# A change to a kernel

A Trainium2 kernel in raw Bass. Each change is traced through the code before it is run; then its result is given, and at the end why.

## The inputs

From the reference program:

~~~python
D_MODEL = 1024
BATCH = 1
SEQ = 256
DEPTH = 2
CHUNK = 64
LOOKBACK_CHUNKS = 8
BAND = (LOOKBACK_CHUNKS + 1) * CHUNK
N_MIXERS = 2
N_HEADS = 16
HEAD_DIM = D_MODEL // N_HEADS
MAX_REL = 128
N_REL = 2 * MAX_REL + 1
SSM_GROUP = 16
SSM_GROUPS = D_MODEL // SSM_GROUP
SSM_STATE = 64
DT_MIN = 1e-3
DT_MAX = 1e-1
N_EXPERT_GROUPS = 4
EXPERTS_PER_GROUP = 8
N_EXPERTS = N_EXPERT_GROUPS * EXPERTS_PER_GROUP
TOP_K = 2
D_EXPERT = D_MODEL // 4
RMS_EPS = 1e-6
NEG_BIG = -1e30
kernel_name = "interleaved_chunkattn_s5_hiermoe"
_drawn_inputs = setup_inputs
def setup_inputs(seed: int = 0) -> dict:
    key = jax.random.key(seed)
    ks = jax.random.split(key, 24)
    n_attn = (DEPTH + 1) // 2
    n_ssm = DEPTH // 2
    D, F = D_MODEL, D_EXPERT
    nrm = jax.random.normal
    f32 = jnp.float32
    log_step = jax.random.uniform(ks[5], (n_ssm, SSM_GROUPS), f32,
                                  float(np.log(DT_MIN)), float(np.log(DT_MAX)))
    lam_im_base = jnp.pi * jnp.arange(SSM_STATE, dtype=f32)
    return {
        "x": nrm(ks[0], (BATCH, SEQ, D), f32),
        "norm_mix": 1.0 + 0.02 * nrm(ks[1], (DEPTH, D), f32),
        "norm_ffn": 1.0 + 0.02 * nrm(ks[2], (DEPTH, D), f32),
        "norm_final": 1.0 + 0.02 * nrm(ks[3], (D,), f32),
        "attn_w_qkv": nrm(ks[4], (n_attn, D, 3 * D), f32) * D ** -0.5,
        "attn_w_o": nrm(ks[6], (n_attn, D, D), f32) * D ** -0.5,
        "attn_rel_bias": 0.1 * nrm(ks[7], (n_attn, N_HEADS, N_REL), f32),
        "ssm_lambda_re": -0.5 + 0.01 * nrm(ks[8], (n_ssm, SSM_GROUPS, SSM_STATE), f32),
        "ssm_lambda_im": lam_im_base + 0.01 * nrm(ks[9], (n_ssm, SSM_GROUPS, SSM_STATE), f32),
        "ssm_log_step": log_step,
        "ssm_b_re": nrm(ks[10], (n_ssm, SSM_GROUPS, SSM_STATE, SSM_GROUP), f32) * (2 * SSM_GROUP) ** -0.5,
        "ssm_b_im": nrm(ks[11], (n_ssm, SSM_GROUPS, SSM_STATE, SSM_GROUP), f32) * (2 * SSM_GROUP) ** -0.5,
        "ssm_c_re": nrm(ks[12], (n_ssm, SSM_GROUPS, SSM_GROUP, SSM_STATE), f32) * SSM_STATE ** -0.5,
        "ssm_c_im": nrm(ks[13], (n_ssm, SSM_GROUPS, SSM_GROUP, SSM_STATE), f32) * SSM_STATE ** -0.5,
        "ssm_d": nrm(ks[14], (n_ssm, D), f32),
        "ssm_w_out": nrm(ks[15], (n_ssm, D, 2 * D), f32) * D ** -0.5,
        "moe_w_group_router": nrm(ks[16], (DEPTH, D, N_EXPERT_GROUPS), f32) * D ** -0.5,
        "moe_b_group_router": 0.01 * nrm(ks[17], (DEPTH, N_EXPERT_GROUPS), f32),
        "moe_w_expert_router": nrm(ks[18], (DEPTH, N_EXPERT_GROUPS, D, EXPERTS_PER_GROUP), f32) * D ** -0.5,
        "moe_b_expert_router": 0.01 * nrm(ks[19], (DEPTH, N_EXPERT_GROUPS, EXPERTS_PER_GROUP), f32),
        "moe_w_gate": nrm(ks[20], (DEPTH, N_EXPERTS, D, F), f32) * D ** -0.5,
        "moe_w_up": nrm(ks[21], (DEPTH, N_EXPERTS, D, F), f32) * D ** -0.5,
        "moe_w_down": nrm(ks[22], (DEPTH, N_EXPERTS, F, D), f32) * F ** -0.5,
    }
def setup_inputs(seed=0):
    import zlib
    import numpy as np
    out = dict(_drawn_inputs(seed))
    spreads = {}
    factors = {}
    for name, (base, spread) in spreads.items():
        noise = np.random.default_rng([zlib.crc32(name.encode()), seed]).standard_normal(out[name].shape)
        drawn = base * np.exp(spread * noise) if base else spread * noise
        out[name] = __import__('jax').numpy.asarray(drawn.astype(out[name].dtype))
    for name, factor in factors.items():
        out[name] = (out[name] * factor).astype(out[name].dtype)
    return out
~~~

## The kernel

This version passes the check below. Parts that the changes do not touch are left out, as marked.

~~~python
from contextlib import ExitStack
import numpy as np
import concourse.bass as bass
from concourse import mybir
F32 = mybir.dt.float32
I32 = mybir.dt.int32
ALU = mybir.AluOpType
ACT = mybir.ActivationFunctionType
AX = mybir.AxisListType
P = 128
D = 1024
T = 256
TT = T // P
KT = D // P
H, HD = 16, 64
# ... lines 16 to 19 left out
G, GC, NS = 64, 16, 64
ST = G * NS // P
Q = 8
NK = T // Q
BLK = 4
GJ = G // BLK
JP = GJ // 2
LAGS = Q + 1
EG, EPG = 4, 8
E = EG * EPG
# ... lines 30 to 34 left out
OCT = 2 * ROUND
QS = OCT * CAP
NO = E // OCT
# ... lines 38 to 43 left out
RING = 4
# ... lines 45 to 49 left out
MAT = D * F // P
GU = 2 * MAT
GUB, HTB, DNB = 4, 7, 5
LEAD = (Q - 1) * GC
NT = Q
SPREAD = (6, 4, 2, 0)
TOE_COPIES = 6
REGROUP = (4, 5, 7, 0)
# ... lines 58 to 64 stand in the diff
        base = (nc.sbuf_base + 63) // 64 * 64
        where = [base]
# ... lines 67 to 71 left out
        def sem(name):
            return ctx.enter_context(nc.semaphore(name))
# ... lines 74 to 89 left out
        before = fixed("before", [P, P])
# ... lines 91 to 149 left out
        bbar = at("bbar", [P, 2, ST, GC], 17952)
# ... lines 151 to 153 left out
        lags = bbar[:].rearrange("p a s c -> p (a s c)")
        wbt = over("wbt", [P, 8, 2, Q, GC], xnT_at)
        stage = over("stage", [P, 4, 512], xnT_at)
        tmp = over("tmp", [P, 1024], normw_at)
        dsk = over("dsk", [P, JP, 2, GC], lam_at)
        turned = at("turned", [P, 4, 512], 15904)
# ... lines 160 to 180 left out
        ps = ctx.enter_context(nc.psum_tensor("ps", [P, 8, 512], F32))
# ... lines 182 to 197 left out
        const_turned, const_evac = sem("const_turned"), sem("const_evac")
        wb_stored, wb_loaded = sem("wb_stored"), sem("wb_loaded")
# ... lines 200 to 205 stand in the diff
            sem(n) for n in ("z_used", "xk_ready", "y_done", "gelu_done", "yT_turned", "yT_evac"))
        s_done, nmax_ready, exp_done, p_ready, pt_done, pt_evac_a = (
# ... lines 208 to 216 left out
        class MoeSems:
            def __init__(self, tag):
# ... lines 219 to 223 left out
                self.gslot_ready = sem(f"gslot_ready_{tag}")
                self.first_done = unwatched if tag.startswith("more") else sem(f"first_done_{tag}")
                self.gu_done = sem(f"gu_done_{tag}")
                self.silu_done = sem(f"silu_done_{tag}")
                self.hid_ready = sem(f"hid_ready_{tag}")
                self.hT_done = sem(f"hT_done_{tag}")
                self.hT_evac = sem(f"hT_evac_{tag}")
# ... lines 231 to 234 left out
                self.x_added = sem(f"x_added_{tag}")
# ... lines 236 to 238 left out
        spill = MoeSems("spill")
# ... lines 240 to 245 left out
        class Pass:
            def __init__(self, S, n, rounds=2, tiles=ROUND, layer=None, octet=None, buf=0):
                self.S, self.n, self.rounds, self.tiles, self.layer = S, n, rounds, tiles, layer
                self.octet, self.spill = octet, tiles == 1
                self.k = rounds * n
                self.units = 1 if self.spill else 4
                self.rows = P
                self.xg = xg_o if self.spill else xg
                self.pick = pick_o if self.spill else pick
# ... lines 255 to 263 stand in the diff
            octs = [Pass(main, NO * layer + j, layer=layer, octet=j, buf=j % 2) for j in range(NO)]
            return octs[:2] + [Pass(spill, layer, rounds=1, tiles=1, layer=layer)] + octs[2:]
        def gate_early(p):
            return p.layer == 1 and p.octet == 0
        def group_of(octet):
            return (octet + 1) % NO
        def ahead_slots(full, layer, turn):
            return 1 + layer + 2 * (full is slot_full) if turn == 1 else 0
        def landed(full, layer, s, turn):
            loads = sum(2 * NO - (s < ahead_slots(full, i, 1)) for i in range(layer))
            loads += turn + 1 - (turn >= 1 and s < ahead_slots(full, layer, 1))
# ... lines 275 to 280 stand in the diff
        class Chain:
            def __init__(self, eng, s, start=0):
# ... lines 283 to 288 left out
        def _(sp):
# ... lines 290 to 342 left out
            def gate_up(layer, e, s, half, full, rows=slice(0, MAT)):
                src = (wg, wu)[half][:, bass.ds(E * layer + e, 1), rows].rearrange("p o n -> p (o n)")
                sp.dma_start(ring[:, s, half * MAT + rows.start:half * MAT + rows.stop], src).then_inc(full, 16)
# ... lines 346 to 348 left out
            def experts(layer):
# ... lines 350 to 371 left out
                def load_behind(turn):
# ... lines 373 to 378 left out
                    sp.wait_ge(S.gu_done, k0 + turn + 1)
                    for at in ups[held:]:
                        rows = slice(MAT // 2, MAT) if at == (1, 1 + layer) else slice(0, MAT)
                        gate_up(layer, expert[at], at[1], 1, second_full[at[1]], rows)
                    if held:
                        sp.wait_ge(spill.gu_done, layer + 1)
# ... lines 385 to 387 left out
                    if turn == 2 * NO - 2 and layer == 0:
                        sp.wait_ge(main.gath_done, 4 * NO)
# ... lines 390 to 417 left out
            def load_ahead(layer):
                e = E * layer + OCT * group_of(0) + ROUND
                for half, w in enumerate((wg, wu)):
                    sp.dma_start(ahead_gu[layer][:, half * MAT:(half + 1) * MAT], w[:, e, :]).then_inc(ahead_full, 16)
                sp.dma_start(ahead_d[layer][:], wd[:, e, :]).then_inc(ahead_full, 16)
                if layer:
                    for half, w in enumerate((wg, wu)):
                        sp.dma_start(ahead_gu_next[:, half * MAT:(half + 1) * MAT], w[:, e + 1, :]).then_inc(ahead_full, 16)
            def other_windows(layer):
                most = sp.value_load(count_i[0:1, layer:layer + 1], min_val=0, max_val=T)
                R = more[layer]
                with sp.If(most > CAP):
                    sp.wait_ge(main.down_done, (2 * NO + 1) * (layer + 1))
                    with sp.Fori(0, WINDOWS - 1) as w:
                        with sp.Fori(0, NO) as it:
                            for r in range(2):
                                sp.wait_ge(R.ring_passed, 2 * NO * w + 2 * it + r + 1)
# ... lines 435 to 438 left out
                    sp.wait_ge(R.down_done, 2 * NO * (WINDOWS - 1))
# ... lines 440 to 452 left out
            def load_regrouped():
                sp.wait_ge(ms_ready, 1)
                sp.wait_ge(tr_done, 4)
                rows = a["x"][0].rearrange("(k r u) d -> r k u d", r=BLK, u=TT)
                for r in range(BLK):
                    sp.dma_start(x[NK * r:NK * (r + 1)], rows[r]).then_inc(x_loaded, 16)
# ... lines 459 to 473 left out
            sp.wait_ge(main.gu_done, 2 * NO)
            sp.wait_ge(wb_stored, 48)
# ... lines 476 to 501 left out
        def _(pool):
# ... lines 503 to 508 left out
            def weigh_rows(layer):
                dst, last = (xn, xw)[layer], 2 * RING * (layer + 1)
# ... lines 511 to 516 left out
                pool.wait_ge(mix_added, last - 2)
                weighed(1, slice(0, late))
                pool.wait_ge(mix_added, last - 1)
                weighed(0, slice(0, P)).then_inc(rows_ready, 1)
                pool.wait_ge(mix_added, last)
# ... lines 522 to 601 left out
            def chunk_outputs(pairs):
                pool.wait_ge(const_evac, 2)
                for i in pairs:
                    if i == 1:
                        pool.wait_ge(main.down_done, 2)
                    if i == 2:
                        pool.wait_ge(main.gu_done, 2)
                    lags = slice(2 * i + 1, 2 * i + 3)
                    t = tmp[:].rearrange("p (l s c) -> p l s c", l=2, c=GC)
                    cr, ci = (wC[:, 0, r].unsqueeze(1).to_broadcast([P, 2, ST, GC]) for r in range(2))
                    ar, ai = (apw[:, r, lags].unsqueeze(3).to_broadcast([P, 2, ST, GC]) for r in range(2))
                    pc(G_.tensor_tensor(wC[:, lags, 0], cr, ar, ALU.mult))
                    pc(G_.tensor_tensor(t, ci, ai, ALU.mult))
                    pc(G_.tensor_tensor(wC[:, lags, 0], wC[:, lags, 0], t, ALU.add))
                    pc(G_.tensor_tensor(wC[:, lags, 1], ci, ar, ALU.mult))
                    pc(G_.tensor_tensor(t, cr, ai, ALU.mult))
                    ins = G_.tensor_tensor(wC[:, lags, 1], wC[:, lags, 1], t, ALU.subtract)
                    pc(ins)
# ... lines 620 to 623 left out
            def chunk_inputs(i):
                mine = slice(8 * i, 8 * (i + 1))
                t = tmp[:].rearrange("p (s m c) -> p s m c", s=8, c=GC)
                br, bi = (bbar[:, r, mine].unsqueeze(2).to_broadcast([P, 8, Q, GC]) for r in range(2))
                ar, ai = (apw[:, r, 0:Q, mine].rearrange("p l s -> p s l").unsqueeze(3).to_broadcast([P, 8, Q, GC])
                          for r in range(2))
                pc(G_.tensor_tensor(wbt[:, :, 0], br, ar, ALU.mult))
                pc(G_.tensor_tensor(t, bi, ai, ALU.mult))
                pc(G_.tensor_tensor(wbt[:, :, 0], wbt[:, :, 0], t, ALU.subtract))
                pc(G_.tensor_tensor(wbt[:, :, 1], br, ai, ALU.mult))
                pc(G_.tensor_tensor(t, bi, ar, ALU.mult))
                pool.wait_ge(raw_loaded, 16 * (1 + i))
                pc(G_.tensor_tensor(dsk[:].rearrange("p j a c -> p (j a) c"), dsk[:].rearrange("p j a c -> p (j a) c"),
                                    ident[:, 0:GC].unsqueeze(1).to_broadcast([P, GJ, GC]), ALU.mult))
# ... lines 638 to 643 stand in the diff
            wc, ws, u1, u2, u3, d8 = (sc[:, j, :] for j in range(6))
            def square():
# ... lines 646 to 650 left out
            def steps():
                def turned(ap):
                    return ap.rearrange("p (b j) -> p j b", b=BLK)
                pc(G_.tensor_copy(wc.rearrange("p (j b) -> p j b", b=BLK), turned(par[:, 3, :])))
                pc(G_.tensor_copy(ws.rearrange("p (j b) -> p j b", b=BLK), turned(par[:, 4, :])))
                pc(G_.tensor_copy(d8.rearrange("p (j b) -> p j b", b=BLK), turned(par[:, 2, :])))
                for i in range(3):
                    square()
                    if i < 2:
                        pc(G_.tensor_tensor(d8, d8, d8, ALU.mult))
                G_.tensor_tensor(d8, d8, d8, ALU.mult).then_inc(tables_ready, 1)
            def tables(sizes):
                co, si = (t[:].rearrange("p j b k -> p (j b) k") for t in (cosT, sinT))
                if sizes[0] == 1:
                    pool.wait_ge(main.gu_done, 2)
                    pc(G_.memset(co[:, :, 0:1], 1.0))
                    pc(G_.memset(si[:, :, 0:1], 0.0))
                for m in sizes:
                    t = t_tmp[:, 0:ST * m].rearrange("p (s m) -> p s m", m=m)
                    wcb = wc.unsqueeze(2).to_broadcast([P, ST, m])
                    wsb = ws.unsqueeze(2).to_broadcast([P, ST, m])
                    c0, s0 = co[:, :, 0:m], si[:, :, 0:m]
                    c1, s1 = co[:, :, m:2 * m], si[:, :, m:2 * m]
                    pc(G_.tensor_tensor(c1, c0, wcb, ALU.mult))
                    pc(G_.tensor_tensor(s1, s0, wcb, ALU.mult))
                    pc(G_.tensor_tensor(t, s0, wsb, ALU.mult))
                    pc(G_.tensor_tensor(c1, c1, t, ALU.subtract))
                    pc(G_.tensor_tensor(t, c0, wsb, ALU.mult))
                    pc(G_.tensor_tensor(s1, s1, t, ALU.add))
                    square()
                if 2 * sizes[-1] == NK:
                    G_.tensor_copy(u1, wc).then_inc(tables_ready, 1)
# ... lines 683 to 700 left out
            load_skip(0)
            discrete_inputs()
# ... lines 703 to 719 stand in the diff
            G_.memset(decayT[:, :, :, 0:1], 0.0).then_inc(tables_ready, 1)
            pool.wait_ge(rows_ready, 3)
            for l in (5, 3, 1):
                G_.memset(toe(l, slice(0, GC * (Q - 1 - l))), 0.0)
# ... lines 724 to 730 left out
            pool.wait_ge(main.x_added, 4 * (2 * NO - 1) + 2)
# ... lines 732 to 734 left out
        def _(act):
# ... lines 736 to 739 left out
            def square_rows():
                act.wait_ge(main.x_added, 4 * (2 * NO - 1) + 2)
                for tt in range(TT):
                    nc.scalar.activation(xn[:, tt, 512:D], x[:, tt, 0:512], ACT.Square, accum_out=small[:, 7, tt:tt + 1])
                act.wait_ge(main.x_added, 4 * (2 * NO - 1) + 3)
# ... lines 745 to 783 left out
            def evac_pT(hp):
                act.wait_ge(pt_done, hp + 1)
                nc.scalar.copy(pT[:], ps[:, 5:7, 0:3 * P]).then_inc(pt_evac_a, 1)
            def evac_o(hp):
                act.wait_ge(o_done, hp + 1)
                rows = ps[:, 7, 0:T].rearrange("p (t q) -> p t q", t=TT)[:, :, ::-1].rearrange("p t (k r u) -> p u r t k", r=BLK, u=TT)
# ... lines 790 to 812 left out
            def take_gathered(p, us):
                for u in us:
                    if u < p.units:
# ... lines 816 to 819 left out
                        else:
                            nc.scalar.copy(xg[:, 2 * u:2 * u + 2, :], ps[:, DNB + u % 2, :].rearrange("p (c s) -> p c s", c=2))\
                              .then_inc(p.S.xg_evac, 1)
            def take_first(p):
                for u in range(4):
                    r, half = divmod(u, 2)
                    act.wait_ge(p.S.gath_done, 4 * p.n + u + 1)
                    nc.scalar.copy(xg[:, 4 * half:4 * half + 4, P * r:P * (r + 1)],
                                   ps[:, DNB + u % 2, :].rearrange("p (c s) -> p c s", c=4)).then_inc(p.S.xg_evac, 1)
                act.wait_ge(p.S.turn_done, p.n + 1)
                nc.scalar.copy(p.pickT[:], ps[:, 0, :].rearrange("p (r t) -> p r t", r=p.rounds)).then_inc(p.S.pt_evac, 1)
            def take_turned(p):
# ... lines 832 to 854 stand in the diff
                    early = r == p.rounds - 1 and gate_early(p)
                    if after and r == p.rounds - 1:
                        take_gathered(after, (0, 1))
# ... lines 858 to 863 stand in the diff
                            act.wait_ge(after.S.gu_done, after.k + 1)
                            nc.scalar.activation(sg[:, 0, 0:F // ROUND], ps[:, GUB, 0:F // ROUND], ACT.Silu)\
# ... lines 866 to 875 stand in the diff
                        act.wait_ge(disc_ready, 5)
                    if p.spill:
                        for h in (0, 1):
                            part = slice(CAP * h, CAP * (h + 1))
                            ins = nc.scalar.activation(y_sb[part, r, 256 * h:256 * (h + 1)], ps[part, DNB, 0:256], ACT.Copy,
                                                       scale=gslot_o[part, 0:1])
                        ins.then_inc(S.yh_done, 1)
                    else:
                        nc.scalar.activation(y_sb[:, r, 0:512], ps[:, DNB, :], ACT.Copy,
                                             scale=p.gslot[:, r:r + 1]).then_inc(S.yh_done, 1)
                if after and not early:
# ... lines 887 to 890 left out
            def layer_moe(layer):
                nc.scalar.activation(sg[:, 0, 0:1], ones[:, 0:1], ACT.Sqrt)
                for g in range(4):
                    tt, half = divmod(g, 2)
# ... lines 895 to 912 left out
                with act.If(most > CAP):
# ... lines 914 to 918 left out
                    act.wait_ge(more[layer].x_added, 4 + 4 * NO * (WINDOWS - 1))
# ... lines 920 to 926 left out
            def take_outputs(h):
                dst = yT[:].rearrange("p (b f) (u r k) -> p f r u b k", f=2, u=TT, r=BLK)[:, h]
                for b in range(2):
                    act.wait_ge(yT_turned, 2 * h + b + 1)
                    src = ps[:, BANK[4 + 2 * h + b], :].rearrange("p (r u b k) -> p r u b k", r=2, u=TT, b=BLK)
                    for r in range(2):
                        ins = nc.scalar.copy(dst[:, 2 * b + r], src[:, r])
                    ins.then_inc(yT_evac, 1)
            layer_moe(0)
            def copy_down(l):
                down = GC * (Q - 1 - l)
                step = P if l == 7 else 64 if l == 3 else 32
                for r0 in range(0, P - down, step):
                    nc.scalar.copy(toe(l, slice(r0 + down, r0 + down + step)), lags[r0:r0 + step]).then_inc(u_evac_a, 1)
# ... lines 941 to 947 stand in the diff
            norm_root(2)
            def take_spread(some):
                for i in some:
                    act.wait_ge(toe_done, i + 1)
                    nc.scalar.copy(toe(SPREAD[i // 2])[:, 512 * (i % 2):512 * (i % 2 + 1)], ps[:, BANK[4 + i % 4], :]).then_inc(u_evac_a, 1)
# ... lines 953 to 955 left out
            for h in range(2):
                act.wait_ge(in_done, 2 * h + 1)
                nc.scalar.copy(s_in[:, 4 * h:4 * h + 2].rearrange("p j r a s -> p (j r a s)"), ps[:, BANK[4 + 2 * h], :])\
# ... lines 959 to 975 left out
        def _(dve):
# ... lines 977 to 1213 left out
            def take_gslot(p):
                dve.wait_ge(p.S.turn_done, p.n + 1)
                if p.spill:
                    V.tensor_copy(gslot_o[:], ps[:, HTB, 256:257]).then_inc(p.S.gslot_ready, 1)
                    return
                for h in range(ROUND):
                    part = slice(CAP * h, CAP * (h + 1))
                    V.tensor_copy(gslot[part, :], ps[part, HTB, 256 + h:256 + h + OCT + ROUND + 1:OCT + ROUND]).then_inc(p.S.gslot_ready, 1)
            def add_combined(p, units):
                order = (0, 2, 1, 3) if p.closes(p.rounds - 1) else range(4)
                for u in units:
# ... lines 1225 to 1230 left out
                    V.tensor_tensor(xs, xs, add, ALU.add).then_inc(p.S.x_added, 1)
            def hidden(p, r, wide):
                dve.wait_ge(p.S.silu_done, p.k + r + 1)
                V.tensor_tensor(hid[:, r, 0:wide], sg[:, r, 0:wide], ps[:, GUB, wide:2 * wide], ALU.mult).then_inc(p.S.hid_ready, 1)
            def moe_dve(p, after, next_pick=None):
                S = p.S
# ... lines 1237 to 1254 stand in the diff
                        add_combined(p, (0, 2))
                    dve.wait_ge(S.down_done, p.downs(r) + p.closes(r))
                    if r == 1 and (p.layer, p.octet) == (0, 0):
                        dve.wait_ge(disc_ready, 5)
                    if p.spill:
                        for h in (2, 3):
                            part = slice(CAP * h, CAP * (h + 1))
                            ins = V.tensor_scalar(y_sb[part, r, 256 * h:256 * (h + 1)], ps[part, DNB, 0:256], gslot_o[part, 0:1],
# ... lines 1263 to 1274 left out
                dve.wait_ge(S.x_added, S.x0 + 4 * p.n + 4)
            def place_factors():
                dve.wait_ge(main.gath_done, 4 * NO)
# ... lines 1278 to 1283 left out
            def take_constants():
                dve.wait_ge(const_turned, 2)
                V.tensor_copy(par[:], ps[:, HTB, 0:5 * ST].rearrange("p (j s) -> p j s", j=5)).then_inc(const_evac, 1)
                dve.wait_ge(const_turned, 3)
                for r in range(2):
                    for half in range(2):
                        for g2 in range(2):
                            part = slice(NS * g2, NS * (g2 + 1))
                            src = ps[part, 2 * r + half, :].rearrange("p (s g c) -> p s g c", g=2, c=GC)[:, :, g2, :]
                            rows = slice(16 * half, 16 * (half + 1))
                            if r == 0:
                                ins = V.tensor_copy(wC[part, 0, 0, rows], src)
# ... lines 1296 to 1316 stand in the diff
                passes = layer_passes(layer)
                routing(layer, passes[0], group_of(0))
# ... lines 1319 to 1321 left out
                for p, after in zip(passes, passes[1:] + [None]):
                    later = [q for q in passes if not (p.spill or q.spill) and q.octet == p.octet + 1]
                    moe_dve(p, after, later[0] if later else None)
                with dve.If(most > CAP):
# ... lines 1326 to 1328 left out
                    dve.sem_inc(W.x_added, 4)
# ... lines 1330 to 1435 left out
        def _(pe):
            mm = nc.tensor.matmul
            def turn_first():
                for g in range(4):
                    tt, half = divmod(g, 2)
# ... lines 1441 to 1449 left out
            def turn_rows(layer):
                for g in range(4):
                    tt, half = divmod(g, 2)
# ... lines 1453 to 1456 left out
            def keep_warm(bank, n):
                for _ in range(n):
                    mm(ps[:, bank, :], ones[:], ident.unsqueeze(1).to_broadcast([P, 4, P]), start=True, stop=True)
# ... lines 1460 to 1482 left out
            def scores(hp):
# ... lines 1484 to 1486 left out
                for h in range(2):
                    rows = slice(HD * h, HD * (h + 1))
# ... lines 1489 to 1502 left out
            def mix(hp):
# ... lines 1504 to 1507 left out
                for h in range(2):
                    rows = slice(HD * h, HD * (h + 1))
# ... lines 1510 to 1564 left out
            def router(layer):
                pe.wait_ge(disc_ready, 1)
                for tt in range(TT):
                    pe.wait_ge(tr_evac, 4 * (layer + 1) + 2 * (tt + 1))
                    for kt in range(KT):
                        ins = mm(ps[:, 5, tt * NR:(tt + 1) * NR], xnT[:, kt, tt * P:(tt + 1) * P], router_w[:, layer, kt, :],
                                 start=(kt == 0), stop=(kt == KT - 1))
                ins.then_inc(logit_done, 1)
                keep_warm(6, WARM["choice"][layer])
                pe.wait_ge(sel_ready, layer + 1)
                mm(ps[:, 3, 0:E], before[:], sel[:, 0, :], start=True, stop=True)
                mm(ps[:, 3, E:2 * E], before[:], sel[:, 1, :], start=True, stop=False)
                mm(ps[:, 3, E:2 * E], ones[:], sel[:, 0, :], start=False, stop=True).then_inc(rank_done, 1)
                mm(ps[:, HTB, 0:E], ones[:], sel[:, 0, :], start=True, stop=False)
# ... lines 1579 to 1585 stand in the diff
                    if u >= 2:
                        pe.wait_ge(p.S.xg_evac, 4 * p.n + u - 1)
                    if p.spill:
                        cs, n, cols = range(KT), CAP, pick_o
                    else:
                        cs, n, cols = range(2 * u, 2 * u + 2), QS, pick
# ... lines 1592 to 1597 stand in the diff
                                         pick[:, tt, part].rearrange("p e s -> p (e s)"), start=(tt == 0), stop=(tt == TT - 1))
                                continue
                            moving = pick_o[:, tt, 0] if p.spill else pick[:, tt].rearrange("p e s -> p (e s)")
                            ins = mm(ps[:, DNB + u % 2, i_c * n:(i_c + 1) * n], xn[:, tt, c * P:(c + 1) * P], moving,
                                     start=(tt == 0), stop=(tt == TT - 1))
                    ins.then_inc(p.S.gath_done, 1)
# ... lines 1604 to 1607 left out
            def turn_pick(p, bank=GUB):
                rows = slice(0, p.rows)
# ... lines 1610 to 1625 left out
            def turn_constants():
# ... lines 1627 to 1629 left out
                for j, src in enumerate((4, 1, 2, 9, 8)):
                    ins = nc.tensor.transpose(ps[:, HTB, j * ST:(j + 1) * ST], disc[:, src, :], ident[0:ST, 0:ST])
# ... lines 1632 to 1637 left out
            def turn_chunk_inputs(bank):
                for st in range(8):
                    for r in range(2):
# ... lines 1641 to 1655 stand in the diff
                    for b in blocks:
                        for tt in range(TT):
                            half = 256 * (TT - 1 - tt)
                            ins = mm(ps[32 * b:32 * (b + 1), REGROUP[r], half:half + 256], ident[here, here],
                                     x[here, tt, 256 * b:256 * (b + 1)], start=True, stop=True, tile_position=(NK * r, 32 * b))
                    if done:
                        ins.then_inc(done, 1)
            def spread(some):
                for i in some:
# ... lines 1665 to 1667 left out
                    mm(ps[:, BANK[4 + i % 4], :], ident_pad[:, GC * l:GC * l + P],
                       lags[:, 512 * (i % 2):512 * (i % 2 + 1)], start=True, stop=True).then_inc(toe_done, 1)
            def block_gate_up(done):
# ... lines 1671 to 1677 left out
                ins.then_inc(done, 1)
            def moe_pe(p, before_p, after, passed=None):
                S, rows = p.S, slice(0, p.rows)
                def loaded(r, full):
# ... lines 1682 to 1687 left out
                    if kept:
                        pe.wait_ge(ahead_full, (80, 192)[p.layer])
                        if full is slot_full or (p.layer and full is down_full):
# ... lines 1691 to 1693 left out
                def gate_ahead(q):
                    for s in range(ROUND):
                        pe.wait_ge(slot_full[s], landed(slot_full, q.layer, s, 2 * q.octet))
                    for c in range(KT):
                        for h in range(ROUND):
# ... lines 1699 to 1706 stand in the diff
                            w = ring[:, h, 0:GU]
                            if h == 0 and p.layer is not None and (p.octet, r) == (0, 1):
                                w = ahead_gu[p.layer]
                            if h == 1 and p.layer == 1 and not p.spill and (p.octet, r) == (0, 1):
                                w = ahead_gu_next
                            w = w[:, half * MAT + F * c:half * MAT + F * (c + 1)]
                            if p.layer is not None and (p.octet, r, h) == (0, 1, 1 + p.layer) and (half == 0 or c < KT // 2):
                                w = extra[:, half * MAT + F * c:half * MAT + F * (c + 1)]
                            if half == 0 and p.layer is not None and p.octet == 0:
                                if (p.layer, r, h) == (1, 0, 0):
                                    w = first_gate[:, F * c:F * (c + 1)]
                                if (p.layer, r, h) == (1, 1, RING - 1):
                                    w = ring[:, 0, F * c:F * (c + 1)]
                                if (p.layer, r, h) == (0, 1, 2):
                                    w = sixth[:, F * c:F * (c + 1)]
                            ins = mm(ps[CAP * h:CAP * (h + 1), GUB, F * half:F * (half + 1)],
                                     p.xg[:, c, CAP * (ROUND * r + h):CAP * (ROUND * r + h + 1)], w,
                                     start=(c == 0), stop=(c == KT - 1), tile_position=(0, CAP * h))
                    ins.then_inc(done, 1)
                def turn_hidden(r):
                    pe.wait_ge(S.hid_ready, p.k + r + 1)
# ... lines 1728 to 1736 left out
                def down_product(r):
                    pe.wait_ge(S.hT_evac, p.k + r + 1)
# ... lines 1739 to 1765 left out
                def combine(r, units=range(4)):
                    if p.spill:
                        for tt in range(TT):
                            for h in range(ROUND):
                                part = slice(CAP * h, CAP * (h + 1))
                                ins = mm(ps[:, h, 256 * tt:256 * (tt + 1)], p.pickT[part, 0, tt * P:(tt + 1) * P],
                                         y_sb[part, 0, 256 * h:256 * (h + 1)], start=True, stop=True, tile_position=(CAP * h, 0))
                                if tt:
                                    ins.then_inc(S.comb_done, 1)
                        return
                    for u in units:
                        tt, b = divmod(u, 2)
                        ins = mm(ps[:, u, :], p.pickT[rows, r, tt * P:(tt + 1) * P], y_sb[rows, r, 512 * b:512 * (b + 1)],
                                 start=(r == 0), stop=(r == p.rounds - 1))
                        if r == p.rounds - 1:
                            ins.then_inc(S.comb_done, 1)
                opens = p.layer is not None and p.octet == 0
# ... lines 1783 to 1787 left out
                for r in range(p.rounds):
                    final = r == p.rounds - 1
                    if r:
# ... lines 1791 to 1803 stand in the diff
                    if r:
                        pe.wait_ge(S.yh_done, p.k + r)
                        pe.wait_ge(S.yl_done, p.k + r)
                        if before_p:
# ... lines 1808 to 1825 stand in the diff
                        pe.wait_ge(count_ready, p.layer + 1)
# ... lines 1827 to 1853 stand in the diff
                    down_product(r)
                    if early:
                        pe.wait_ge(after.S.pt_evac, after.n + 1)
                        gate_ahead(after)
                    if r == 0:
                        if opens:
                            pe.wait_ge(S.pt_evac, p.n + 1)
                            if p.layer == 0:
# ... lines 1862 to 1869 stand in the diff
                    turn_pick(after)
                if p.layer == 0 and p.closes(p.rounds - 1):
                    pe.wait_ge(S.x_added, 4 * p.n + 2)
# ... lines 1873 to 1875 left out
                combine(p.rounds - 1, (1, 3) if p.closes(p.rounds - 1) else range(4))
# ... lines 1877 to 1894 left out
            def windows(layer):
                with nc.body(f"pe_windows_{layer}", valid_engines=[pe.engine], parent=branch_at[layer]):
                    W = more[layer]
                    pe.wait_ge(main.x_added, 4 * NO * (layer + 1))
                    pe.sem_inc(W.ring_passed, 1)
                    with pe.Fori(0, WINDOWS - 1) as w:
                        with pe.Fori(0, NO) as it:
                            p = Pass(W, NO * w + it)
                            pe.wait_ge(W.x_added, 4 * p.n + 4)
                            moe_start(p)
                            moe_pe(p, None, None, W.ring_passed)
                    if layer == 0:
                        pe.wait_ge(W.x_added, 4 + 4 * NO * (WINDOWS - 1))
# ... lines 1908 to 1910 left out
            pe.wait_ge(main.x_added, 4 * NO)
# ... lines 1912 to 1929 left out
            for j in range(GJ):
                if j % 4 == 0:
                    pe.wait_ge(u_evac_d, 2 + j // 4)
                for b in range(BLK):
                    st = JP * (b % 2) + j // 2
# ... lines 1935 to 1958 left out
            def earlier_chunks(h):
                for r in range(2):
                    pe.wait_ge(xk_ready, 2 * h + r + 1)
                    for i in range(JP // 2):
                        for b in range(BLK):
                            for par_g in range(2):
                                jp = JP // 2 * h + i
                                st = JP * b + jp
                                rows = slice(NS * par_g, NS * (par_g + 1))
# ... lines 1968 to 1978 left out
            def unit(i, h, first=False, last=False):
                s, tt = divmod(i, TT)
                if first:
                    pe.wait_ge(slot_full[s], landed(slot_full, 0, s, 2 * NO - 1) + 32)
# ... lines 1983 to 2031 left out
~~~

## The check

Each version is built for the chip and then run in the instruction-level simulator with its race detector on. The run must end, and the outputs must be finite and agree with the reference within bounds. A version can fail by a data race, a semaphore race, a deadlock, NaN or inf, wrong values, a read of memory that it has not written, or a refusal by the build. The simulator fills memory that was never written with NaN and refuses most reads of bytes that still belong to an earlier tile.

## Change 1, to the kernel above

~~~diff
--- before.py
+++ after.py
@@ -58,7 +58,7 @@
 BANK = (0, 4, 5, 7, 1, 2, 3, 6)
 EARLY_SPREAD = 3
 FIRST_HEADS = 4
-WARM = {"start": 2, "choice": (5, 3), "ranks": 1, "regrouping": 1, "last lags": 4}
+WARM = {"start": 2, "choice": (5, 3), "ranks": 1, "regrouping": 1, "last up": 4}
 def trunk_program(nc, a, out):
     ctx = ExitStack()
     with ctx:
@@ -200,6 +200,7 @@
         maps_loaded, regrouped = sem("maps_loaded"), sem("regrouped")
         toe_done = sem("toe_done")
         tab_ready, tab_turned, tab_evac = (sem(n) for n in ("tab_ready", "tab_turned", "tab_evac"))
+        lags_done, lags_evac = sem("lags_done"), sem("lags_evac")
         sixth_full, u_turned, u_evac_a, u_evac_d = (sem(n) for n in ("sixth_full", "u_turned", "u_evac_a", "u_evac_d"))
         in_done, in_evac_a, in_evac_d, in_turned = (sem(n) for n in ("in_done", "in_evac_a", "in_evac_d", "in_turned"))
         z_used, xk_ready, y_done, gelu_done, yT_turned, yT_evac = (
@@ -255,9 +256,12 @@
                 self.pickT = pickT_o if self.spill else pickT[buf]
                 self.gslot = gslot_o if self.spill else gslot
                 self.gslots = 1 if self.spill else ROUND
-                self.table = None if self.spill else (None, 1, 2, 3)[octet or 0]
             def closes(self, r):
                 return self.octet == NO - 1 and r == 1
+            def piece(self, r):
+                if self.layer or self.layer is None or r:
+                    return None
+                return 1 if self.spill else (None, 0, 2, 3)[self.octet]
             def downs(self, r):
                 return self.k + r + 1 + (self.layer if self.octet is not None else 0)
         def layer_passes(layer):
@@ -275,6 +279,10 @@
             return 16 * loads + (64 + 32 * layer if full is slot_full else 16 * (s == 0))
         def toe(l, part=slice(0, P)):
             return ring[part, l // 2, GU + D * (l % 2):GU + D * (l % 2 + 1)]
+        def lag_places(p):
+            if p.spill:
+                return ps[:, GUB, 0:JP * GC], ps[:, HTB, 384:384 + JP * GC]
+            return ps[:, DNB, 0:JP * GC], ps[:, DNB + 1, 0:JP * GC]
         norms = [a["norm_mix"][0], a["norm_ffn"][0], a["norm_mix"][1], a["norm_ffn"][1], a["norm_final"]]
         out_rows = out[0].rearrange("(k r u) d -> u r k d", r=BLK, u=TT)
         block = ctx.enter_context(nc.Block())
@@ -638,6 +646,7 @@
                 G_.tensor_tensor(wbt[:, :, 1], wbt[:, :, 1], t, ALU.add).then_inc(tab_ready, 1)
                 pool.wait_ge(tab_ready, i + 1)
             def store_inputs(i):
+                pool.wait_ge(lags_evac, i + 1)
                 pool.wait_ge(tab_evac, 2 * (i + 1))
                 load_skip(i + 1)
                 pool.dma_start(wb_dram[:, i, :], turned[:].rearrange("p b n -> p (b n)")).then_inc(wb_stored, 16)
@@ -703,17 +712,17 @@
             powers()
             pool.wait_ge(main.first_done, 2)
             chunk_inputs(0)
-            chunk_outputs((0, 1))
+            chunk_outputs((0,))
             store_inputs(0)
             chunk_inputs(1)
-            chunk_outputs((2,))
-            steps()
-            tables((1, 2, 4, 8))
+            chunk_outputs((1, 2))
             store_inputs(1)
             chunk_inputs(2)
-            tables((16,))
+            steps()
+            tables((1, 2))
             store_inputs(2)
             chunk_inputs(3)
+            tables((4, 8, 16))
             pool.wait_ge(wb_stored, 48)
             chunk_outputs((3,))
             pc(G_.tensor_copy(decayT[:].rearrange("p j b k -> p (j b) k"), d8.unsqueeze(2).to_broadcast([P, ST, NK])))
@@ -832,23 +841,17 @@
                 act.wait_ge(p.S.turn_done, p.n + 1)
                 nc.scalar.copy(p.pickT[0:p.rows], ps[0:p.rows, GUB, 0:p.rounds * T].rearrange("p (r t) -> p r t", r=p.rounds))\
                   .then_inc(p.S.pt_evac, 1)
-            def take_table(n):
-                act.wait_ge(tab_turned, n)
+            def take_table(i):
+                if i in (1, 2):
+                    act.wait_ge(wb_stored, 16 * i)
+                act.wait_ge(tab_turned, i + 1)
                 for b in (2, 3):
-                    ins = nc.scalar.copy(turned[:, b], ps[:, b, :])
+                    ins = nc.scalar.copy((turned, stage)[i == 3][:, b], ps[:, b, :])
                 ins.then_inc(tab_evac, 1)
             def moe_act(p, after):
                 S = p.S
                 slots = CAP if p.spill else P
                 for r in range(p.rounds):
-                    if r == 0 and p.layer == 0 and p.table == 3:
-                        act.wait_ge(wb_stored, 16 * 2)
-                        take_table(3)
-                    if p.layer == 0 and p.closes(r):
-                        act.wait_ge(tab_turned, 5)
-                        for b in range(4):
-                            ins = nc.scalar.copy(stage[:, b], ps[:, b, :])
-                        ins.then_inc(tab_evac, 1)
                     if not p.spill:
                         act.wait_ge(S.gu_done, p.k + r + 1)
                         nc.scalar.activation(sg[:, r, :], ps[:, GUB, 0:F], ACT.Silu).then_inc(S.silu_done, 1)
@@ -858,6 +861,8 @@
                     act.wait_ge(S.hT_done, p.k + r + 1)
                     nc.scalar.copy(hidT[:, r, :, 0:slots], ps[:, HTB, 0:FT * slots].rearrange("p (j s) -> p j s", j=FT))\
                       .then_inc(S.hT_evac, 1)
+                    if p.piece(r) is not None:
+                        take_table(p.piece(r))
                     if after and r == p.rounds - 1:
                         take_gathered(after, (2, 3))
                         if after.spill:
@@ -866,10 +871,6 @@
                               .then_inc(after.S.silu_done, 1)
                     if early:
                         take_turned(after)
-                    if r == 0 and p.layer == 0 and p.table and p.table < 3:
-                        if p.table == 2:
-                            act.wait_ge(wb_stored, 16 * 1)
-                        take_table(p.table)
                     act.wait_ge(S.down_done, p.downs(r))
                     act.wait_ge(S.gslot_ready, p.gslots * (p.n + 1))
                     if r == 1 and (p.layer, p.octet) == (0, 0):
@@ -941,7 +942,7 @@
             act.wait_ge(main.x_added, 4 * (NO - 1) + 2)
             chunk_squares(0)
             act.wait_ge(main.down_done, 2 * NO + 1)
-            act.wait_ge(tab_evac, 8)
+            act.wait_ge(lags_evac, 4)
             copy_down(5)
             act.wait_ge(main.x_added, 4 * NO)
             chunk_squares(1)
@@ -1237,18 +1238,15 @@
                 if next_pick:
                     make_pick(next_pick, group_of(next_pick.octet))
                 for r in range(p.rounds):
-                    if r == 0 and p.layer == 0 and p.table == 3:
-                        take_table(3, (DNB, DNB + 1))
-                    if r == 1 and p.layer == 0 and p.octet == NO - 1:
-                        take_lags(3, (DNB, DNB + 1))
+                    if p.layer == 0 and p.closes(r):
                         place_factors()
                     if not p.spill:
                         hidden(p, r, F)
                     if after and after.spill and r == p.rounds - 1:
                         hidden(after, 0, F // ROUND)
-                    if r == 0 and p.layer == 0:
-                        if p.table and p.table < 3:
-                            take_table(p.table, (GUB, HTB))
+                    if p.piece(r) is not None:
+                        take_lags(p)
+                        take_table(p.piece(r))
                     if r == 0:
                         dve.wait_ge(S.gslot_ready, p.gslots * (p.n + 1))
                     if p.closes(r):
@@ -1296,21 +1294,20 @@
                             else:
                                 ins = V.tensor_scalar(wC[part, 0, 1, rows], src, -1.0, None, ALU.mult)
                 ins.then_inc(const_evac, 1)
-            def take_lags(i, banks):
+            def take_lags(p):
+                i = p.piece(0)
+                dve.wait_ge(lags_done, i + 1)
+                for par_g, at_lags in enumerate(lag_places(p)):
+                    ins = V.tensor_tensor(bbar[:, par_g, JP * i:JP * (i + 1), :],
+                                          at_lags.rearrange("p (j c) -> p j c", c=GC), dsk[:, :, par_g, :], ALU.add)
+                ins.then_inc(lags_evac, 1)
+            def take_table(i):
+                if i in (1, 2):
+                    dve.wait_ge(wb_stored, 16 * i)
                 dve.wait_ge(tab_turned, i + 1)
-                for par_g, bank in enumerate(banks):
-                    ins = V.tensor_tensor(bbar[:, par_g, JP * i:JP * (i + 1), :],
-                                          ps[:, bank, 0:JP * GC].rearrange("p (j c) -> p j c", c=GC), dsk[:, :, par_g, :], ALU.add)
+                for b in range(2):
+                    ins = V.tensor_copy((turned, stage)[i == 3][:, b], ps[:, b, :])
                 ins.then_inc(tab_evac, 1)
-            def take_table(n, banks):
-                if n == 2:
-                    dve.wait_ge(wb_stored, 16 * 1)
-                elif n == 3:
-                    dve.wait_ge(wb_stored, 16 * 2)
-                dve.wait_ge(tab_turned, n)
-                for b in range(2):
-                    V.tensor_copy(turned[:, b], ps[:, b, :])
-                take_lags(n - 1, banks)
             def layer_moe(layer):
                 i = 2 * layer + 1
                 norm(i, first=1)
@@ -1579,7 +1576,7 @@
                 mm(ps[:, HTB, 0:E], ones[:], sel[:, 1, :], start=False, stop=True).then_inc(rank_done, 1)
                 keep_warm(6, WARM["ranks"])
                 pe.wait_ge(xn_ready, 4 * layer + 4)
-            def gather(p, us, halves=False):
+            def gather(p, us, halves=False, beside=None):
                 for u in us:
                     if u >= p.units:
                         continue
@@ -1592,6 +1589,8 @@
                     if halves:
                         cs, n, part = range(4 * (u % 2), 4 * (u % 2) + 4), P, slice(ROUND * (u // 2), ROUND * (u // 2 + 1))
                     for i_c, c in enumerate(cs):
+                        if beside:
+                            lag_products(beside, (2 * c, 2 * c + 1))
                         for tt in range(TT):
                             if halves:
                                 ins = mm(ps[:, DNB + u % 2, i_c * n:(i_c + 1) * n], xn[:, tt, c * P:(c + 1) * P],
@@ -1641,15 +1640,16 @@
                         ins = nc.tensor.transpose(ps[:, bank + st // 2, (2 * (st % 2) + r) * P:(2 * (st % 2) + r + 1) * P],
                                                   wbt[:, st, r].rearrange("p m c -> p (m c)"), ident)
                 ins.then_inc(tab_turned, 1)
-            def lag_products(i, banks):
-                pe.wait_ge(tab_ready, i + 1)
-                for st in range(JP):
+            def lag_products(p, sts):
+                i = p.piece(0)
+                for st in sts:
                     for r in range(2):
-                        for par_g, bank in enumerate(banks):
+                        for par_g, at_lags in enumerate(lag_places(p)):
                             rows = slice(NS * par_g, NS * (par_g + 1))
-                            ins = mm(ps[:, bank, GC * st:GC * (st + 1)], wbt[rows, st, r].rearrange("p m c -> p (m c)"),
+                            ins = mm(at_lags[:, GC * st:GC * (st + 1)], wbt[rows, st, r].rearrange("p m c -> p (m c)"),
                                      wC[rows, 0, r, JP * i + st, :], start=(r == 0), stop=(r == 1), tile_position=(NS * par_g, 0))
-                return ins
+                    if st == JP - 1:
+                        ins.then_inc(lags_done, 1)
             def regroup(blocks, done=None):
                 for r in range(BLK):
                     here = slice(NK * r, NK * (r + 1))
@@ -1699,8 +1699,10 @@
                             ins = mm(ps[CAP * h:CAP * (h + 1), GUB, 0:F], q.xg[:, c, CAP * h:CAP * (h + 1)],
                                      ring[:, h, F * c:F * (c + 1)], start=(c == 0), stop=(c == KT - 1), tile_position=(0, CAP * h))
                     ins.then_inc(q.S.first_done, 1)
-                def gate_up(r, half, done):
+                def gate_up(r, half, done, beside=None):
                     for c in range(KT):
+                        if beside:
+                            lag_products(beside, (c,))
                         if opens and (r, half, c) == (0, 0, KT // 2):
                             pe.wait_ge(S.xg_evac, 4 * p.n + 2)
                         for h in range(p.tiles):
@@ -1791,13 +1793,12 @@
                         pe.wait_ge(S.hid_ready, p.k + r)
                         if opens:
                             pe.wait_ge(S.xg_evac, 4 * p.n + 4)
-                    if r == 1 and p.layer == 0 and p.octet == NO - 1:
+                    sums_first = p.layer == 0 and p.closes(r)
+                    if sums_first:
                         pe.wait_ge(S.yh_done, p.k + r)
                         pe.wait_ge(S.yl_done, p.k + r)
-                        keep_warm(GUB, WARM["last lags"])
-                        lag_products(3, (DNB, DNB + 1)).then_inc(tab_turned, 1)
                         pe.wait_ge(before_p.S.x_added, 4 * before_p.n + 4)
-                        turn_chunk_inputs(0)
+                        combine(r - 1)
                     if not p.spill and not (r == 0 and before_p and gate_early(before_p)):
                         loaded(r, slot_full)
                         gate_up(r, 0, S.first_done)
@@ -1808,18 +1809,20 @@
                             pe.wait_ge(before_p.S.x_added, 4 * before_p.n + 4)
                         elif passed:
                             pe.wait_ge(S.x_added, 4 * p.n + 4)
-                        if p.layer == 0 and not p.table:
+                        if p.layer == 0 and p.octet == 0:
                             pe.wait_ge(const_evac, 2)
-                        if p.layer == 0 and p.closes(r):
-                            pe.wait_ge(tab_evac, 8)
-                        combine(r - 1)
+                        if sums_first:
+                            keep_warm(DNB, WARM["last up"])
+                        else:
+                            combine(r - 1)
                     elif before_p:
                         pe.wait_ge(before_p.S.yh_done, before_p.k + before_p.rounds)
                         pe.wait_ge(before_p.S.yl_done, before_p.k + before_p.rounds)
-                    if r == 0 and p.layer == 0 and p.table == 3:
-                        lag_products(2, (DNB, DNB + 1))
-                        pe.wait_ge(before_p.S.x_added, 4 * before_p.n + 4)
-                        turn_chunk_inputs(0)
+                    table = p.piece(r) is not None
+                    if table and p.spill:
+                        pe.wait_ge(S.hid_ready, p.k + 1)
+                    if table:
+                        pe.wait_ge(tab_ready, p.piece(r) + 1)
                     if r == 0 and opens:
                         gather(p, (2, 3), halves=True)
                         picked(p)
@@ -1827,27 +1830,26 @@
                         turn_pick(p, 0)
                     if not p.spill:
                         loaded(r, second_full)
-                        gate_up(r, 1, S.gu_done)
+                        gate_up(r, 1, S.gu_done, p if table else None)
                     if final and after:
                         picked(after)
-                        gather(after, (0, 1))
+                        gather(after, (0, 1), beside=p if table else None)
+                    if table and not p.spill:
+                        pe.wait_ge(before_p.S.x_added, 4 * before_p.n + 4)
+                        turn_chunk_inputs(0)
                     if r == 0:
                         pe.wait_ge(S.gslot_ready, p.gslots * (p.n + 1))
                     turn_hidden(r)
+                    if table and p.spill:
+                        pe.wait_ge(before_p.S.x_added, 4 * before_p.n + 4)
+                        turn_chunk_inputs(0)
                     if final and after:
                         gather(after, (2, 3))
                         pe.wait_ge(after.S.xg_evac, after.units * (after.n + 1))
                         if after.spill:
                             block_gate_up(after.S.gu_done)
-                    if r == 0 and p.layer == 0 and p.table and p.table < 3:
-                        pe.wait_ge(before_p.S.x_added, 4 * before_p.n + 4)
-                        pe.wait_ge(S.hT_evac, p.k + 1)
-                        lag_products(p.table - 1, (GUB, HTB))
-                        turn_chunk_inputs(0)
-                    if r == 0 and p.layer == 0 and p.table == 3:
-                        pe.wait_ge(tab_evac, 6)
-                    if r == 1 and p.layer == 0 and p.octet == NO - 1:
-                        pe.wait_ge(tab_evac, 8)
+                    if table:
+                        pe.wait_ge(lags_evac, p.piece(r) + 1)
                     early = final and gate_early(p)
                     if early:
                         turn_pick(after)
@@ -1862,8 +1864,8 @@
                                 turn_constants()
                         if p.spill:
                             pe.wait_ge(before_p.S.x_added, 4 * before_p.n + 4)
-                        if p.layer == 0 and p.table:
-                            pe.wait_ge(tab_evac, 2 * p.table)
+                        if table:
+                            pe.wait_ge(tab_evac, 2 * p.piece(r) + 2)
                 if after and not early:
                     if after.spill:
                         pe.wait_ge(after.S.hid_ready, after.k + 1)
~~~

### Trace

1. Hunks in order.
- `WARM`: key "last lags" becomes "last up".
- New semaphores `lags_done`, `lags_evac`.
- `Pass.table` is replaced by `piece(r)`.
- `lag_places`: spill uses banks GUB=4 (columns 0:128) and HTB=7 (384:512); others use DNB=5 and 6 (0:128).
- `store_inputs` waits for `lags_evac` ≥ i+1.
- Pool order: `chunk_outputs`, `steps`, `tables` regrouped around the stores.
- ACT `take_table(i)`: banks 2, 3 to `turned` or `stage`, now after the `hidT` copy; `lags_evac` ≥ 4 before `copy_down(5)`.
- DVE: `take_lags(p)`, then `take_table(i)` for banks 0, 1, each with its own increment.
- PE: `lag_products` interleaved into `gather` and `gate_up`; `turn_chunk_inputs(0)` moved; early `combine`; `keep_warm(DNB)`.

2. Schedule. `(None, 0, 2, 3)` gives NO=4. GJ=16, JP=8, so JP·GC=128. The pass order is oct0, oct1, spill, oct2, oct3, with pieces none, 0, 1, 2, 3, all at r=0. Before, pieces 0, 1, 2 ran in oct1, oct2, oct3 at r=0 and piece 3 in oct3 r=1. Window passes have `layer is None`, layer 1 is truthy: both give None.

3. Counts. `tab_turned`: one per piece, total 4 (earlier 5); the waits are i+1. `tab_evac`: ACT 1 plus DVE 1 per piece, total 8 as before; PE waits 2, 4, 6, 8. Piece i+1's increments need `tab_turned` i+2, which PE issues after its wait for 2i+2, so each value has one meaning. `lags_done`: in `gate_up`, c=7 gives st=7, once. In `gather(after, (0, 1), beside=p)` for spill, u=0 gives c=0,1, sts 0–3; u=1 gives c=2,3, sts 4–7. One increment, on the last matmul; the Trainium skill (TensorE) states matmuls end in program order. Counts hold.

4. Can pool and PE wait on each other? Pool: inputs(0), outputs(0), store(0) needs `lags_evac` 1 and `tab_evac` 2 (oct1 r0, needing only `tab_ready` 1). inputs(1) gives `tab_ready` 2. outputs(1,2) need `down_done` 2 and `gu_done` 2, both oct0. store(1) needs piece 1 evacuated; that waits `wb_stored` 16, issued by store(0). inputs(2) precedes oct2; store(2), inputs(3) precede oct3 r0. `raw_loaded` 16(1+i) comes from `load_skip(i)`, issued earlier on pool. `tables_ready` order is unchanged: steps, tables(16), `decayT` memset. Consumers are left out. No cycle appears.

5. Non-spill piece, PE against DVE and ACT. PE: `gate_up(r,1)` increments `lags_done` before the c=7 matmuls, then `gu_done`; waits `before_p.x_added`; turns; `turn_hidden` waits `hid_ready`. DVE order is `hidden`, `take_lags`, `take_table`, none needing later PE work. `before_p`'s `add_combined` precedes in DVE's stream, and for oct2 the spill combine precedes on PE. Banks 5, 6 were last read for `y_sb` of `before_p`, closed by the `yh_done`/`yl_done` waits, and by ACT gathers, closed by `xg_evac` at `after.units * (after.n + 1)` in the previous pass. `down_product` rewrites 5, 6 after `pe.wait_ge(lags_evac, piece+1)`. Accumulation: lag groups in banks 5, 6 each close (r=0 start, r=1 stop) before the next start, and gate_up groups live in bank 4, so no `first_mm` clears an open group. The two row tiles use separate banks.

6. Spill piece, bank 4. `block_gate_up` output is read by ACT silu and by DVE `hidden(after, 0, ...)`; `pe.wait_ge(S.hid_ready, p.k + 1)` covers both before the lag writes. The spill `pickT_o` evacuation (`take_turned`, bank 4) is the other reader: is it done? The wait on `pt_evac` lies in left-out lines (1783–1787); ACT's `take_turned(after)` ends oct1 before oct2's gathers are taken. Before the change, `turn_pick(after)` at the end of spill was the next writer of bank 4; now lag products write much earlier, at u=0 of the gather. `hid_ready` for spill fires during oct1 r=1, before `turn_pick(after)` of oct1's end (`pe.wait_ge(after.S.hid_ready, after.k + 1)` sits just before it), so it does not cover `pt_evac`. What remains is the elif branch: `before_p.yh_done` is incremented by ACT before `if after and not early: take_turned`, so it does not cover it either. Coverage rests on lines 1610–1625 and 1783–1787, left out; whether `turn_pick` writes bank 4 for spill follows from `take_turned` reading `ps[0:p.rows, GUB, ...]`, which it does.

7. Spill piece, bank 7. `turn_pick` also places `gslot` in `ps[:, HTB, 256:257]`, read by DVE `take_gslot`. PE waits `S.gslot_ready` only after the gather: `if r == 0: pe.wait_ge(S.gslot_ready, ...)` follows `gather(after, (0, 1), beside=...)`. The lag matmuls write HTB 384:512, other columns of the same bank. The Trainium skill (PSUM) states disjoint columns in one bank and quadrant still collide. Is the DVE read ordered first? `picked(after)` precedes the gather and waits for oct2's pick. DVE makes that pick as `next_pick` at the start of oct1 (`later` skips spill), so it precedes `take_gslot(spill)` and orders nothing here. Between oct1's `turn_pick(spill)` and the lag products, the printed PE waits are: oct1's final `combine` (waits left out, 1873–1875), `yh_done`/`yl_done` of oct1, `hid_ready`, `tab_ready` 2. `yl_done` is DVE's `y_sb` write at r=1, followed in lines 1263–1274 by the tail holding `take_gslot(after)`, which needs `turn_done`; PE's `turn_pick` follows `down_product`, and `yl_done` needs only `down_done`. `tab_ready` 2 follows store(0), which depends on oct1 r0 only. No printed wait reaches `take_gslot(spill)` or `take_turned(spill)`.

8. Spill, later accesses. `turn_hidden` writes HTB columns 0:64 while DVE `take_lags` may read HTB 384:512: DVE waits only `lags_done` 2, and PE's `lags_evac` wait comes after `turn_hidden` and `gather(after, (2, 3))`. PE's write waits `gslot_ready` and `hid_ready`, both earlier than `take_lags` in DVE's stream. ACT's `hidT` copy then reads bank 7 after `hT_done`, also unordered with `take_lags`. All cover 128 partitions on DVE's side, so bank and quadrant coincide with nothing between them. This is fully on printed lines, apart from the body of `turn_hidden` (1728–1736), whose target is fixed by ACT's source `ps[:, HTB, 0:FT * slots]`.

9. Remaining places. `wbt` and `dsk` rewrites: `store_inputs` waits `lags_evac` and `tab_evac` before `load_skip` and the next `chunk_inputs`. `stage` overlays `wbt`; copies wait `tab_turned` 4, the last PE read, after the lag products. `sums_first` `combine(0)` follows `tab_evac` 8 at the end of r=0. `keep_warm(DNB)` follows `yh_done`/`yl_done`; "last up" exists in `WARM`. `copy_down(5)` reads `bbar` behind `lags_evac` 4. Later `stage` readers are left out.

10. Weighing. Counts and liveness close. The spill pass places lags in bank 7 beside the `hidT` transpose: DVE's read in `take_lags` is unordered against PE's write and ACT's read of that bank (step 8), and the lag writes appear unordered against the `gslot` and `pickT` reads (steps 6, 7). Byte ranges differ in bank 7, but bank conflicts count as races. The forecast is a data race in the spill pass of layer 0.

Verdict before the run: it fails with a data race (chance of passing: 22 in 100).

### Result

The version failed with a data race.

~~~text
PsumBankConflict: PSUM bank conflict (core 0): PE WRITE(ps) and the earlier DVE READ(ps) both use PSUM bank 7, partitions 0-31, and nothing orders them: the earlier instruction is DVE instruction #221 and engine PE is only synchronized with DVE instructions through #220.
Prior Instruction I-3021 : DVE TensorCopy wait:S[turn_done_spill]>=1 out=[dt.float32@gslot_o_78_set:[[1, 128], [1, 1]]] in=[dt.float32@ps_set+3840:[[4096, 128], [1, 1]]]  update:S[gslot_ready_spill]++1
Current Instruction I-5034 :  PE Matmult out=[dt.float32@ps_set+3968:[[4096, 128], [1, 16]]] in=[dt.float32@wC_115_set+589952:[[9216, 64], [1, 16]], dt.float32@wbt_120_set+131072:[[2048, 64], [1, 128]]] start_tensor_calc=True stop_tensor_calc=False tile_size=(64, 128) tile_position=(64, 0) 
~~~

## Trying a fix

Step 7 found it: DVE #221 (I-3021) is `take_gslot(spill)`, signalling `gslot_ready_spill`; I-5034 is the first `par_g` 1 lag matmul, at 3968 = 7·512 + 384. Step 8's `take_lags` against `turn_hidden` is the same slip in bank 7 and needs its own wait.

~~~diff
--- before.py
+++ after.py
@@ -1822,4 +1822,5 @@
                     if table and p.spill:
                         pe.wait_ge(S.hid_ready, p.k + 1)
+                        pe.wait_ge(S.gslot_ready, p.gslots * (p.n + 1))
                     if table:
                         pe.wait_ge(tab_ready, p.piece(r) + 1)
@@ -1840,4 +1841,6 @@
                     if r == 0:
                         pe.wait_ge(S.gslot_ready, p.gslots * (p.n + 1))
+                    if table and p.spill:
+                        pe.wait_ge(lags_evac, p.piece(r) + 1)
                     turn_hidden(r)
                     if table and p.spill:
~~~

The first wait puts the `gslot_o` copy before every bank 7 lag write; the second puts `take_lags` before `turn_hidden`. Neither adds an increment. `take_lags` needs only `lags_done` 2, so no cycle appears on printed lines. The bank 4 matmul just before I-5034 drew no report, so its `pickT` read is likely ordered. The main risk is a later hidden fault, in the moved tables or in oct2 and oct3. Chance of passing: 77 in 100.

The patched version passed the check.

The run confirms that the two waits together let the check pass; the patched version was not run on a chip. They are real orderings, so the patch cures the reported race. The second wait was not tested alone. It gives up the overlap of `take_lags` with `turn_hidden`. That the `pickT` read of bank 4 is ordered rests on left-out lines and on the missing report, as the forecast's "likely" concedes.

## Why change 1 failed

The rule that decides the case is in the Trainium skill (PSUM): two engines on one bank and quadrant collide even on disjoint columns, with an error status and wrong reads or dropped writes. On a chip the run would therefore go wrong whenever the two overlap in time. In the original kernel the `gslot_ready` wait preceded `turn_hidden`, the spill pass's first write of bank 7 that the printed lines point to.

The trace in hindsight. Step 7 found the reported pair, but step 10 ranked it behind step 8 and hedged it ("appear unordered"), although the lag writes come first on PE. Step 8's fault follows from the printed lines, with only the body of `turn_hidden` left out; no run reported it, and the patched version's `lags_evac` wait closes it. Step 6's bank 4 doubt rested on left-out lines; the earlier bank 4 lag matmul drew no report and the patched version adds no `pt_evac` wait, so unseen lines likely cover it. Step 10's "appear unordered" against the `pickT` read is therefore not borne out. Step 7's placing of `take_gslot` in DVE's tail was a guess; the message fits it if #220 is the write behind `yl_done`, but does not name #220.

To carry over. When a change places new matmul outputs in free columns of a PSUM bank already in use, list every ACT and DVE access of that bank before and after them. Check that each earlier access in the same quadrants is ordered, directly or through another wait, before the first new write. Check also that the new read is ordered before the next access there by another engine, because disjoint columns in one bank and quadrant still collide.
